# A change to a kernel

A Trainium2 kernel in raw Bass. Each change is traced through the code before it is run; then its result is given, and at the end why.

## The inputs

From the reference program:

~~~python
D_MODEL = 2048
BATCH = 1
SEQ = 256
DEPTH = 1
N_MIXERS = 4
GROUP_WIDTH = D_MODEL // N_MIXERS
GDN_HEADS = 4
GDN_HEAD_DIM = GROUP_WIDTH // GDN_HEADS
MLSTM_HEADS = 4
MLSTM_HEAD_DIM = GROUP_WIDTH // MLSTM_HEADS
RGLRU_BLOCKS = 4
RGLRU_BLOCK_DIM = GROUP_WIDTH // RGLRU_BLOCKS
RGLRU_C = 8.0
RWKV_HEAD_DIM = 64
RWKV_HEADS = GROUP_WIDTH // RWKV_HEAD_DIM
RWKV_DECAY_LORA = 64
RWKV_A_LORA = 64
RWKV_GATE_LORA = 128
CONV_WIDTH = 4
CHUNK = 64
FFN_HIDDEN = -(-8 * D_MODEL // (3 * 256)) * 256
NORM_EPS = 1e-6
RWKV_LN_EPS = 64e-5
GDN_COLS = 4 * GROUP_WIDTH + 2 * GDN_HEADS
MLSTM_COLS = 4 * GROUP_WIDTH + 2 * MLSTM_HEADS
RGLRU_COLS = 2 * GROUP_WIDTH
RWKV_COLS = 3 * GROUP_WIDTH + RWKV_DECAY_LORA + RWKV_A_LORA + RWKV_GATE_LORA
IN_COLS = GDN_COLS + MLSTM_COLS + RGLRU_COLS + RWKV_COLS
MIXER_SPLITS = [GDN_COLS, GDN_COLS + MLSTM_COLS, GDN_COLS + MLSTM_COLS + RGLRU_COLS]
_first_inputs = first_inputs
_narrow_inputs = first_inputs
MEM_LEN = 256
def setup_inputs(seed=0):
    out = dict(first_inputs(seed))
    for name, value in second_inputs(seed + 1).items():
        if name != "x":
            out[name + "_2"] = value
    return out
def setup_inputs(seed=0):
    import zlib
    import numpy as np
    out = dict(_drawn_inputs(seed))
    spreads = {}
    factors = {'mem_2': 8.0,
     'norm_in_g_2': 8.0,
     'norm_mem_g_2': 8.0,
     'w_in_2': 8.0,
     'w_mem_kv_2': 8.0,
     'w_proj_a_2': 8.0,
     'w_proj_b_2': 8.0,
     'w_proj_m_2': 8.0,
     'w_out_2': 8.0}
    for name, (base, spread) in spreads.items():
        noise = np.random.default_rng([zlib.crc32(name.encode()), seed]).standard_normal(out[name].shape)
        drawn = base * np.exp(spread * noise) if base else spread * noise
        out[name] = __import__('jax').numpy.asarray(drawn.astype(out[name].dtype))
    for name, factor in factors.items():
        out[name] = (out[name] * factor).astype(out[name].dtype)
    return out
~~~

## The kernel

This version passes the check below. Parts that the changes do not touch are left out, as marked.

~~~python
from collections import namedtuple
from contextlib import ExitStack
from functools import partial
import numpy as np
import concourse.bass as bass
from concourse import mybir
ALU = mybir.AluOpType
ACT = mybir.ActivationFunctionType
F32 = mybir.dt.float32
F32R = mybir.dt.float32r
AX_X = mybir.AxisListType.X
MUL, ADD, SUB, MAX, MIN, BYP = ALU.mult, ALU.add, ALU.subtract, ALU.max, ALU.min, ALU.bypass
D = 2048
T = 256
FFN = 5632
NG = FFN // 512
NRAW = 3
NSPL = 4
LEAD = 4
LATE = {256: 2, 512: 1}
LAM = float(np.exp(-0.5))
C_ID, C_ONE, C_BD, C_SI, C_SS, C_BSS, C_BSI, C_M1, C_M1T = range(9)
C_LV = 9
NCM = C_LV + 6
C_TRI, C_UP, C_TRI4, C_MOD4, C_TRI16, C_MOD16 = range(6)
def constants():
    i = np.arange(128)
    r, c = i[:, None], i[None, :]
    bd = (r // 64) == (c // 64)
    m = [r == c, np.ones((128, 128)), bd, r <= c, r < c, bd & (r < c), bd & (r <= c),
         (r // 2 == c // 2) & (r > c), (r // 2 == c // 2) & (r < c)]
    for b in (2, 4, 8, 16, 32, 64):
        m.append((r // (2 * b) == c // (2 * b)) & (r // b > c // b))
    msk = np.concatenate([x.astype(np.float32) for x in m], 1)
    rst = np.ones((128, 256), np.float32)
    rst[:, ::64] = 0.0
    rst2 = np.ones((128, 256), np.float32)
    rst2[0:64, ::128] = 0.0
    sg = np.zeros((128, 8), np.float32)
    sg[:, 0] = 1.0
    sg[96:, 0] = -1.0
    sg[:, 1] = -1.0
# ... lines 43 to 61 left out
def layouts(I):
    def by_dim(a):
        return np.ascontiguousarray(a.T.reshape(16, 128, T).transpose(1, 0, 2))
    tab, at = np.zeros((128, 3 * 128), np.float32), [0, 0]
    for it in PARAMS:
        if it is None:
            at = [at[0] + 1, 0]
            continue
# ... lines 70 to 78 left out
    return {"x_dim": by_dim(I["x"][0]), "mem_dim": by_dim(I["mem_2"][0]), "params": tab, "heads": head,
# ... lines 80 to 83 left out
    def tick(self, *name):
        self.n += 1
        if name:
            assert self.value.setdefault(name, self.n) == self.n, name
        return self.sem, 1
    def at(self, *name):
        return self.sem, self.value[name]
    def now(self):
        return self.sem, self.n
class Guess(Mark):
    def at(self, *name):
        return self.sem, self.value.get(name, 1)
class Ring:
    def __init__(self, tiles):
        self.tiles, self.n, self.place, self.order, self.empty = tiles, 0, {}, [], {}
    def take(self, *name):
        n = len(self.tiles)
        self.place[name] = self.n % n
        before = self.order[self.n - n] if self.n >= n else None
        self.order.append(name)
        self.n += 1
        return self.tiles[self.place[name]], self.empty.get(before)
    def of(self, *name):
        return self.tiles[self.place[name]]
    def free(self, mark, *name):
        self.empty[name] = mark
# ... lines 110 to 266 left out
def program(nc, I, out):
    ctx = ExitStack()
    with ctx:
# ... lines 270 to 295 left out
        def mask(k):
            return cm[:, 128 * k:128 * (k + 1)]
# ... lines 298 to 312 left out
        def ts(tt):
            return slice(128 * tt, 128 * tt + 128)
        ident, ones = mask(C_ID), mask(C_ONE)
# ... lines 316 to 318 left out
        def ps3(b, a):
            return b[:, :].rearrange("p (a b) -> p a b", a=a)
# ... lines 321 to 351 left out
        SC = (RU + 14 * RW_ + 7) // 8 * 8
# ... lines 353 to 403 left out
        pcol, at = {}, [0, 0]
# ... lines 405 to 527 left out
        def tensor(e, S, ring, lane):
# ... lines 529 to 531 left out
            rw_p, rw_a, rw_v, ml_p, ml_a, ml_v = (S[n] for n in ("rw_p", "rw_a", "rw_v", "ml_p", "ml_a", "ml_v"))
# ... lines 533 to 535 left out
            def take(*name):
                b, empty = ring.take(*name)
                if empty:
                    e.wait_ge(*empty)
                return b
# ... lines 541 to 660 left out
            def scan(L):
# ... lines 662 to 670 left out
                m1(b[0:4, T:2 * T], ident[:, 96:100], gc, False).then_inc(*gt_p.tick("mv"))
# ... lines 672 to 679 left out
                t.then_inc(*gt_p.tick("col"))
# ... lines 681 to 729 left out
            def invert_heads(mp, mv, ma, key, GT, X, XTr, T1, levels, pace):
# ... lines 731 to 736 left out
                for lv in range(levels):
# ... lines 738 to 748 left out
                    banks = [take(*key, step, lv, c) for c in range(2)]
                    for k, par, c in order:
                        if step == "m2":
                            t = m1(packed4(banks[c], b)[half(c ^ par), k, :, :], XT_(k, par, c),
                                   every(T_(k, par, c).unsqueeze(1), b, 0)[:, 0, :, :], k == 0)
                        else:
                            t = m1(packed(banks[c], c, b)[:, 4 * par + k, :, :], T_(k, par, c),
                                   every(XT_(k, par, c).unsqueeze(1), b, 1)[:, 0, :, :], k == 0 and par == 0)
                        done(t, k, par, c, step, lv)
                    yield pace
            def join(mp, mv, key, GT, X, XTr, T1, pace):
                a, z = half(0), half(1)
                b = take(*key, "m1", "j")
# ... lines 762 to 766 left out
                b = take(*key, "m3", "j")
# ... lines 768 to 772 left out
            def sums(mp, ma, key, tiles, heads=1):
                b = take(*key, "s")
                ind = ones[:, 0:1] if heads == 1 else mask(C_BD)[:, 0:128:64]
                for k, tile in enumerate(tiles):
                    if k % 2 == 0:
                        e.wait_ge(*ma.at(*key, k))
                    for tt in range(2):
                        o = heads * (2 * k + tt)
                        for c in range(2):
                            t = m1(b[half(c), o:o + heads], tile[:, 128 * tt + 64 * c:128 * tt + 64 * c + 64], ind, k == 0 and tt == 0)
                t.then_inc(*mp.tick(*key, "s"))
            def spread(mp, mv, key, n, col, heads=1):
                e.wait_ge(*mv.at(*key, "r"))
                for k in range(0, n, 2):
                    b = take(*key, "b", k)
                    for j in range(2):
                        for tt in range(2):
                            o = heads * (2 * (k + j) + tt)
                            if heads == 1:
                                t = e.transpose(b[:, 256 * j + 128 * tt:256 * j + 128 * tt + 128], col[:, o:o + 1].broadcast_to([128, 128]),
                                                ident)
                                continue
                            for h in range(heads):
                                q = slice(128 // heads * h, 128 // heads * (h + 1))
                                t = m1(b[q, 256 * j + 128 * tt:256 * j + 128 * tt + 128],
                                       col[:, o + h:o + h + 1].broadcast_to([128, 128 // heads]), ident, j == 0 and tt == 0)
                    t.then_inc(*mp.tick(*key, "b", k))
            def rwkv(L):
                bd = mask(C_BD)
                L.upto("w3")
                for _ in range(4):
                    yield 2.5
                g2, w2 = v2(SGo, 512), w2s[:, :]
                e.wait_ge(s_w2, 48)
                e.wait_ge(*rw_a.at("sig"))
                for m in range(0, 4, 2):
                    b = take("rw", "g2", m)
                    for j in range(2):
# ... lines 811 to 813 left out
                for hh in range(2):
                    u3 = lambda k: v3(SC + 512 * k, 2, T)
                    R_, K_, V_ = (wU[:, 4 * q + 2 * hh:4 * q + 2 * hh + 2, 1:] for q in range(3))
                    Wi, Wp, kk, Bt = (u3(k) for k in (2, 3, 4, 5))
                    banks = [take("rw", hh, "lora", q) for q in range(2)]
                    for j in range(2):
                        for q in range(2):
                            t = m1(banks[q][:, 256 * j:256 * j + 256], w2[half(q), ts(2 * hh + j)], wU[half(q), 12, 1:], j == 0)
                            if j:
                                t.then_inc(*rw_p.tick(hh, "lora", q))
                    tok3 = [v3(SC + 512 * (8 + k), 2, T) for k in range(3)]
                    At, Kt, Rt = Wp, Wi, R_
                    def by_token(n, src):
                        turn(rw_p, (hh, "tok", n), [src[:, m, ts(tt)] for tt in range(2) for m in range(2)])
                    e.wait_ge(*rw_v.at("sh", 11 if hh else 9))
                    by_token(0, V_)
                    yield 3 + hh
                    sums(rw_p, rw_a, (hh, "kk"), [u3(7)[:, k, :] for k in range(2)], 2)
                    yield 3 + hh
                    b = take("rw", hh, "bon")
                    e.wait_ge(*rw_v.at(hh, "rk"))
                    m1(b[:, :], bd, u3(6), True).then_inc(*rw_p.tick(hh, "bon"))
                    spread(rw_p, rw_v, (hh, "kk"), 2, col_rw, 2)
                    yield 4 + 4 * hh
                    e.wait_ge(*rw_v.at(hh, "Bt"))
                    by_token(1, Bt)
                    e.wait_ge(*rw_v.at(hh, "Kt"))
                    by_token(2, Kt)
# ... lines 842 to 847 left out
                    def product(name, lh, rh):
                        banks = [take("rw", hh, name, par) for par in range(2)]
# ... lines 850 to 857 left out
                    def within(name, lh, rh, cross=False):
                        banks = [take("rw", hh, name, par) for par in range(2)]
                        for m in range(2):
                            for tt in range(2):
                                n = 2 * m + tt
                                for par in range(2):
                                    for c in range(2):
                                        s = slice(64 * (2 * tt + c), 64 * (2 * tt + c) + 64)
# ... lines 866 to 876 left out
                    banks = [take("rw", hh, "NV", c) for c in range(2)]
                    e.wait_ge(*rw_a.at(hh, "tok", 2))
# ... lines 879 to 891 left out
                    for c in range(4):
# ... lines 893 to 904 left out
                        b = take("rw", hh, "Z", c)
                        if c:
                            e.wait_ge(*rw_v.at(hh, "rhs", c))
                        else:
                            e.wait_ge(*rw_a.at(hh, "NV", 1))
# ... lines 910 to 917 left out
                        b = take("rw", hh, "S", c)
                        e.wait_ge(*rw_a.at(hh, "Z", c))
# ... lines 920 to 928 left out
                    Y = u3(15)
                    e.wait_ge(*rw_a.at(hh, "Z", 3))
                    banks = [take("rw", hh, "Y", par) for par in range(2)]
# ... lines 932 to 936 left out
                                mm(banks[par][half(par), ts(n)], Vk[:, tt, h:h + 64], RK[par][:, n, :], n == 0, False)
                            for par in range(2):
                                m1(banks[par][half(par), ts(n)], Z[:, 4 * par + n, :], RBv[par][:, n, :], False)
                    for m in range(2):
                        for c in range(1, 4):
                            for par in range(2):
                                q = half(par)
                                t = m1(banks[par][q, 256 * m + 64 * c:256 * m + 64 * c + 64], Sc[c][q, m, :],
                                       Rt[q, m, 64 * c:64 * c + 64], False)
                                if m and c == 3:
                                    t.then_inc(*rw_p.tick(hh, "Y", par))
                    yield 2
                    b = take("rw", hh, "mu")
                    e.wait_ge(*rw_a.at(hh, "Y", 1))
                    m1(b[:, :], bd, Y, True).then_inc(*rw_p.tick(hh, "mu"))
                    yield 2
                    sums(rw_p, rw_a, (hh, "var"), [u3(0)[:, k, :] for k in range(2)], 2)
                    yield 2 + 2 * hh
                    spread(rw_p, rw_v, (hh, "var"), 2, col_rw, 2)
                    yield 4 + hh
            def mlstm(L):
                Q, K = mix[:, 0:4, :], mix[:, 8:12, :]
                for q in range(2):
                    while not L.done(f"m{q}"):
                        yield
                    for _ in range(5 + 2 * q):
                        yield
# ... lines 964 to 966 left out
                for h in range(4):
                    S_ = [v2(MU + 1024 * (h % 2) + 256 * s, 256 - 128 * s) for s in range(2)]
                    b = take("ml", "MB", h)
                    e.wait_ge(*gt_v.at("end"))
                    t = m1(b[:, 0:256], ident[:, h:h + 1].broadcast_to([128, 128]), grows[3], True)
                    if h == 0:
                        e.wait_ge(*gt_a.at("m"))
                        for tt in range(2):
                            t = m1(b[:, 256 + 4 * tt:260 + 4 * tt], grows[4][:, ts(tt)], ident[:, 0:4], False)
                    t.then_inc(*ml_p.tick("MB", h))
                    b = take("ml", "KQ", h)
# ... lines 978 to 982 left out
                    b = take("ml", "H", h)
# ... lines 984 to 1184 left out
            def attB(L):
                L.upto("kb2", 10)
                e.wait_ge(*drain_a.at("kb2", "T", 1))
                heads = []
# ... lines 1189 to 1199 left out
        def scalar(e, S, ring, lane):
# ... lines 1201 to 1203 left out
            rw_p, rw_a, rw_v, ml_p, ml_a, ml_v = (S[n] for n in ("rw_p", "rw_a", "rw_v", "ml_p", "ml_a", "ml_v"))
# ... lines 1205 to 1209 left out
            def high_first(n):
                e.wait_ge(s_first[n], 16)
                e.copy(ringH[:, 0, w_parts[n]], raw[:, 0, w_parts[n]]).then_inc(*(hi.tick(0) if n == 2 else hi.tick("first", n)))
            def high(h):
# ... lines 1214 to 1217 left out
                e.copy(ringH[:, h % NSPL, 0:nh * cols], raw[:, u % NRAW, h0 * cols:(h0 + nh) * cols]).then_inc(*hi.tick(h))
            def drain(B):
# ... lines 1220 to 1255 left out
                if B.mode == "M":
                    e.copy(rows_of_pair(tag), PP[B.n % 2][:, :, 0:T]).then_inc(*drain_a.tick(tag))
# ... lines 1258 to 1279 left out
            def square(x, q, b, sums, to, *name):
                if st_a.n:
                    e.wait_ge(*st_a.now())
                act(to, x[:, b, 512 * q:512 * q + 512], ACT.Square, accum_out=sums[:, b, q:q + 1]).then_inc(*st_a.tick(*name, q, b))
# ... lines 1284 to 1289 left out
            def high_h(g):
                if g >= 2:
                    e.wait_ge(*use.at(half_end[f"d{g - 2}.3"] - 1))
                for b in range(2):
                    d = 4 * (g % 2) + 2 * b
                    e.wait_ge(*tr_p.at("h", g, b))
                    e.copy(hS[:, d:d + 2, 0, :], ps3(ring.of("h", g, b), 2)).then_inc(*drain_a.tick("h", g, b))
            def high_crossed(g):
# ... lines 1298 to 1301 left out
                for tt in range(2):
                    e.copy(hS[:, d:d + 4, 0, ts(tt)].rearrange("p k (i c) -> p i k c", c=32), by_quarter(hT, tt)).then_inc(
# ... lines 1304 to 1312 left out
            def place_rope(tag):
                q = int(tag[-1])
                for tt in range(2):
                    e.wait_ge(*tr_p.at("rope", tag, tt))
                    e.copy(roped[tag[:2]][:, 4 * q:4 * q + 4, ts(tt)], ps3(ring.of("rope", tag, tt), 4)).then_inc(
# ... lines 1318 to 1354 left out
            def norm(L):
# ... lines 1356 to 1361 left out
                e.copy(gateS[:, 0:2048], small[:, 127:128].broadcast_to([128, 2048])).then_inc(*gt_a.tick("z"))
# ... lines 1363 to 1367 left out
                e.copy(gH, wsm.rearrange("p k (g h) -> p k g h", g=4)).then_inc(*gt_a.tick("gh"))
                yield
                for h in range(2):
                    ks = slice(8 * h, 8 * h + 8)
                    act(sqs[:, ks, :], x_dim[:, ks, :], ACT.Square).then_inc(*nx_a.tick("sq", ks.stop))
# ... lines 1373 to 1409 left out
            def squares_of_memory(L):
                for n in range(4):
# ... lines 1412 to 1415 left out
                    act(memk, memk, ACT.Square, accum_out=small[:, o:o + 1]).then_inc(*me_a.tick("ss", n))
# ... lines 1417 to 1431 left out
            def rwkv(L):
# ... lines 1433 to 1436 left out
                act(wU[0:64, 12, 1:], wU[0:64, 12, 1:], ACT.Tanh).then_inc(*rw_a.tick("th"))
                e.wait_ge(*rw_v.at("sh", 13))
                act(wU[:, 13, 1:], wU[:, 13, 1:], ACT.Sigmoid).then_inc(*rw_a.tick("sig"))
# ... lines 1440 to 1442 left out
                for m in range(0, 4, 2):
                    e.wait_ge(*rw_p.at("g2", m))
                    e.copy(yw[:, m:m + 2, :], ps3(ring.of("rw", "g2", m), 2)).then_inc(*rw_a.tick("g2", m))
                    ring.free(rw_a.now(), "rw", "g2", m)
                yield
                for hh in range(2):
                    u3 = lambda k: v3(SC + 512 * k, 2, T)
# ... lines 1450 to 1454 left out
                    act(u3(7), kk, ACT.Square).then_inc(*rw_a.tick(hh, "kk", 0))
                    for q in range(2):
                        b = ring.of("rw", hh, "lora", q)
# ... lines 1458 to 1461 left out
                        t.then_inc(*rw_a.tick(hh, "lo", q))
                        ring.free(rw_a.now(), "rw", hh, "lora", q)
                    yield
                    e.wait_ge(*rw_v.at(hh, "c"))
                    act(W_, c_, ACT.Exp, scale=-LAM).then_inc(*rw_a.tick(hh, "W"))
                    act(Wi, c_, ACT.Exp, scale=LAM).then_inc(*rw_a.tick(hh, "Wi"))
                    e.wait_ge(*rw_v.at(hh, "wp0"))
                    act(Wp, Wp, ACT.Exp, scale=-LAM).then_inc(*rw_a.tick(hh, "Wp"))
                    tok3 = [v3(SC + 512 * (8 + k), 4, 128) for k in range(3)]
                    def by_token(n):
                        e.wait_ge(*rw_p.at(hh, "tok", n))
                        e.copy(tok3[n], ps3(ring.of(hh, "tok", n), 4)).then_inc(*rw_a.tick(hh, "tok", n))
                        ring.free(rw_a.now(), hh, "tok", n)
                    by_token(0)
                    square_roots(rw_v, rw_a, (hh, "kk"), col_rw)
                    yield
                    yield
                    by_token(1)
                    by_token(2)
                    for _ in range(4):
                        yield
                    for c in range(2):
                        e.wait_ge(*rw_p.at(hh, "NV", c))
                        e.copy(v2(SC + 512 * 6, 512)[half(c), :], ring.of("rw", hh, "NV", c)[half(c), :]).then_inc(
                            *rw_a.tick(hh, "NV", c))
                        ring.free(rw_a.now(), "rw", hh, "NV", c)
                    yield
                    yield from others(11)
                    Z, Y = v3(SC + 512 * 14, 8, 64), u3(15)
                    for c in range(4):
# ... lines 1492 to 1494 left out
                        e.wait_ge(*rw_p.at(hh, "Z", c))
                        e.copy(Z.rearrange("p (a m t) e -> p a m t e", a=2, m=2)[p, :, :, c // 2, :],
                               ring.of("rw", hh, "Z", c)[p, 0:256].rearrange("p (a m e) -> p a m e", a=2, m=2)).then_inc(
                            *rw_a.tick(hh, "Z", c))
                        ring.free(rw_a.now(), "rw", hh, "Z", c)
                        yield
                        if c < 3:
                            yield
                    for par in range(2):
                        q = half(par)
                        e.wait_ge(*rw_p.at(hh, "Y", par))
                        e.copy(Y[q, :, :], ring.of("rw", hh, "Y", par)[q, :].rearrange("p (m t) -> p m t", m=2)).then_inc(
                            *rw_a.tick(hh, "Y", par))
                        ring.free(rw_a.now(), "rw", hh, "Y", par)
                    yield
                    e.wait_ge(*rw_v.at(hh, "mu"))
                    act(u3(0), u3(15), ACT.Square).then_inc(*rw_a.tick(hh, "var", 0))
                    yield
                    square_roots(rw_v, rw_a, (hh, "var"), col_rw)
                    yield
                    yield
            def conv(L, tag, src, n, pname, k0, dst, ma, mv, name, silu=True, per=2):
                for k in range(n):
                    act(dst[:, k, :], src[:, k, 0:T], *((ACT.Copy,) if silu else (ACT.Identity, pc("rglru_conv_b", k0 + k))),
                        scale=pc(pname, k0 + k)).then_inc(*ma.tick(*name, "tap", k))
                for k in range(n):
                    if silu:
                        e.wait_ge(*mv.at(*name, k))
# ... lines 1523 to 1525 left out
            def head_norm(name, pairs, col, ma, mv):
                for k, (src, tmp) in enumerate(pairs):
                    act(tmp, src, ACT.Square).then_inc(*ma.tick(*name, 2 * k))
                square_roots(mv, ma, name, col)
            def mlstm(L):
# ... lines 1531 to 1545 left out
                for h in range(4):
# ... lines 1547 to 1549 left out
                    if h == 0:
                        e.copy(low_m.rearrange("p (h t) -> p h t", t=2),
                               ring.of("ml", "MB", h)[:, 256:264].rearrange("p (t h) -> p h t", t=2)).then_inc(*ml_a.tick("lm"))
                    e.copy(v2(MU + 1024 * (h % 2) + 512, T), ring.of("ml", "MB", h)[:, 0:T]).then_inc(*ml_a.tick("E", h))
# ... lines 1554 to 1564 left out
            def gdn(L):
# ... lines 1566 to 1569 left out
                for q in range(3):
# ... lines 1571 to 1574 left out
                    if q < 2:
                        e.wait_ge(*gd_a.at("cv", q, 3))
                        for k in (0, 2):
                            act(u4(4 + 2 * q)[:, k:k + 2, :], cd[:, 4 * q + k:4 * q + k + 2, :], ACT.Square).then_inc(
# ... lines 1579 to 1583 left out
                for dst, name in ((Vt[:, 0:4, :], ("vt", 0)), (Vt[:, 4:8, :], ("vt", 1)), (Kt, ("kt",))):
                    e.wait_ge(*gd_p.at(*name))
                    e.copy(dst, ps3(ring.of(*name), 4)).then_inc(*gd_a.tick(*name))
# ... lines 1587 to 1590 left out
                for dst, name in ((Gb, "gb"), (Bb, "bb")):
                    for h in range(0, 4, 2):
                        e.wait_ge(*gd_p.at(name, h))
                        e.copy(dst[:, h:h + 2, :], ps3(ring.of(name, h), 2)).then_inc(*gd_a.tick(name, h))
# ... lines 1595 to 1613 left out
                for ch in range(2):
                    e.wait_ge(*gd_p.at("vn", ch))
                    e.copy(v3(SC + 1024 * 6 + 512 * ch, 4, 128), ps3(ring.of("gd", "vn", ch), 4)).then_inc(*gd_a.tick("vn", ch))
# ... lines 1617 to 1629 left out
            def gelu(L):
# ... lines 1631 to 1633 left out
                act(GA, mix[:, 8:12, :], ACT.Square).then_inc(*rg_a.tick("sq"))
# ... lines 1635 to 1638 left out
            def rglru(L):
# ... lines 1640 to 1643 left out
                for hf in range(2):
# ... lines 1645 to 1667 left out
                    act(Rr, Aa, ACT.Square).then_inc(*rg_a.tick(hf, "t"))
# ... lines 1669 to 1673 left out
            def split(name, dst, src, ks, ready):
                def go(L):
                    for k in ks:
                        ready(k)
                        e.copy(dst[:, k, 0, :], src(k)).then_inc(*sp_a.tick(name, k))
# ... lines 1679 to 1709 left out
            def ysplit(n):
                def go(L):
                    e.wait_ge(*at_v.at(("B", 3, 1), "o"))
                    e.wait_ge(s_over[f"ys.{n}"], 128)
                    for tt in range(2):
                        rows = yS[:, 4 * n:4 * n + 4, 0, ts(tt)].rearrange("p k (i c) -> p i k c", c=32)
                        e.copy(rows, by_quarter(ys_of[n], tt)).then_inc(*sp_a.tick("ys", n, tt))
                    yield
                return go
            def mgsplit(L):
                e.wait_ge(*use.at(half_end["s3.2"] - 1))
                for n in range(3):
                    e.wait_ge(s_over[f"mg.{n}"], 128)
                    for tt in range(2):
                        rows = nS[:, 4 * n:4 * n + 4, 0, ts(tt)].rearrange("p k (i c) -> p i k c", c=32)
                        e.copy(rows, by_quarter(mg[:, :, 512 * n:512 * n + 512], tt)).then_inc(*sp_a.tick("mg", n, tt))
                        yield
            def pair_split(name, dst, k0, k1):
                def go(L):
                    for k in range(k0, k1, 2):
                        e.wait_ge(*tr_p.at(name, k))
                        e.copy(dst[:, k:k + 2, 0, :], ps3(ring.of(name, k), 2)).then_inc(*sp_a.tick(name, k))
# ... lines 1732 to 1748 left out
            def turned(c, n):
                for a in range(0, n, 4):
                    m1 = min(a + 4, n)
                    e.wait_ge(*at_p.at(c, "t", a))
                    e.copy(PT[:, 128 * a:128 * m1], ring.of(c, "t", a)[:, 0:128 * (m1 - a)]).then_inc(*at_a.tick(c, "t", a))
# ... lines 1754 to 1794 left out
        def vector(e, S, ring, lane):
# ... lines 1796 to 1798 left out
            rw_p, rw_a, rw_v, ml_p, ml_a, ml_v = (S[n] for n in ("rw_p", "rw_a", "rw_v", "ml_p", "ml_a", "ml_v"))
# ... lines 1800 to 1802 left out
            tt2, tsc, stt = e.tensor_tensor, e.tensor_scalar, e.scalar_tensor_tensor
# ... lines 1804 to 1816 left out
            def drain(B):
                tag, what, bk = B.tag, kind[B.tag], PS[2 * (B.n % 2):2 * (B.n % 2) + 2]
                if B.mode == "M":
                    e.wait_ge(*drain_a.at(tag))
                    rows = rows_of_pair(tag)
                    tt2(rows, rows, PP[B.n % 2][:, :, T:2 * T], ADD).then_inc(*drain_v.tick(tag))
# ... lines 1823 to 1825 left out
                for b in range(2):
# ... lines 1827 to 1833 left out
                    elif what == "p":
# ... lines 1835 to 1841 left out
                        if br:
                            own(drain_v)
                            tt2(m_, m_, prd, ADD).then_inc(*drain_v.tick(*(("mg", n, b) if br == 2 else ())))
                    elif what in roped:
                        rope(tag, b, bk[b])
                    else:
# ... lines 1848 to 1857 left out
                        tt2(x, x, bk[b][:, :], ADD).then_inc(*drain_v.tick(*name))
# ... lines 1859 to 1891 left out
            def mean(mv, name, last, sums, dst, eps):
                e.wait_ge(*st_a.at(*last))
                e.tensor_reduce(dst, sums, AX_X, ADD).then_inc(*mv.tick())
                own(mv)
                tsc(dst, dst, 1.0 / D, eps, MUL, ADD).then_inc(*mv.tick(*name))
            def rope(tag, tt, ps):
# ... lines 1898 to 1906 left out
                tt2(t_, x, cos_.unsqueeze(1).unsqueeze(1).broadcast_to([128, 4, 2, 64]), MUL).then_inc(*drain_v.tick())
                stt(out=r_[:, :, 0, :], in0=x[:, :, 1, :], scalar=-1.0, in1=bc(sin_, 4), op0=MUL, op1=MUL).then_inc(*drain_v.tick())
                tt2(r_[:, :, 1, :], x[:, :, 0, :], bc(sin_, 4), MUL).then_inc(*drain_v.tick(*name))
                own(drain_v)
                tt2(ropeT[:, tt, :], ropeT[:, tt, :], ropeR[:, tt, :], ADD).then_inc(*drain_v.tick("rope", tag, tt))
# ... lines 1912 to 1914 left out
            def unit(i):
# ... lines 1916 to 1936 left out
                if s.pos == 4 and s.block.n and blocks[s.block.n - 1].tag == f"fu{NG - 1}":
                    g = NG - 1
                    for b in range(2):
                        d = 4 * (g % 2) + 2 * b
                        e.wait_ge(*drain_a.at("h", g, b))
                        tt2(hS[:, d:d + 2, 1, :], ps3(ring.of("h", g, b), 2), hS[:, d:d + 2, 0, :].bitcast(F32), SUB).then_inc(
# ... lines 1943 to 1956 left out
            def folded(*widths):
                for n in widths:
                    own(nx_v)
                    tt2(sqs[:, 0:n, :], sqs[:, 0:n, :], sqs[:, n:2 * n, :], ADD).then_inc(*nx_v.tick(*(("sum",) if n == 1 else ())))
            def norm(L):
                e.wait_ge(*pool.at("small"))
                e.tensor_copy(gateS[:, 2048:4096], small[:, 127:128].broadcast_to([128, 2048])).then_inc(*gt_v.tick("z"))
# ... lines 1964 to 1976 left out
            def scan(L):
# ... lines 1978 to 1981 left out
                tsc(rxb, ring.of("nx", "r")[:, 0:T], 1.0 / D, 1e-6, MUL, ADD).then_inc(*nx_v.tick())
                tsc(rx, ring.of("nx", "r")[:, T:T + 2], 1.0 / D, 1e-6, MUL, ADD).then_inc(*nx_v.tick("ms"))
# ... lines 1984 to 1997 left out
                tsc(zr, zr, small[:, 0:1], csg[:, 0:1], ADD, MUL).then_inc(*gt_v.tick("zr"))
# ... lines 1999 to 2001 left out
                stt(out=e_, in0=zr, scalar=0.0, in1=gc, op0=MAX, op1=ADD).then_inc(*gt_v.tick())
# ... lines 2003 to 2006 left out
                e.tensor_tensor_scan(gc, crst[:, 256:512], e_, 0.0, MUL, ADD).then_inc(*gt_v.tick("scan"))
# ... lines 2008 to 2021 left out
                e.wait_ge(*gt_p.at("col"))
                e.tensor_copy(gcol[:, :, :].rearrange("p t (n h) -> p (t n) h", n=3),
                              ring.of("gt", "col")[:, 0:96].rearrange("p (q c) -> p q c", c=16)[:, :, 0:4]).then_inc(
# ... lines 2025 to 2028 left out
                stt(out=m_[0:4, :], in0=m_[0:4, :], scalar=-1.0, in1=zr[0:4, :], op0=MUL, op1=SUB).then_inc(*gt_v.tick())
                own(gt_v)
                tsc(m_[0:4, :], m_[0:4, :], 88.0, None, MIN).then_inc(*gt_v.tick("mm"))
                e.tensor_copy(e_[0:4, :], zr[0:4, :]).then_inc(*gt_v.tick("end"))
                yield
            def lam(L):
# ... lines 2035 to 2037 left out
                tsc(Sv, Eq, 2.0, None, ADD).then_inc(*rg_v.tick())
# ... lines 2039 to 2047 left out
                for k in (17, 15, 13, 11, 9, 7, 5, 3, 1):
                    tt2(Pq, Pq, S2, MUL).then_inc(*rg_v.tick())
                    own(rg_v)
                    tsc(Pq, Pq, 1.0 / k, None, ADD).then_inc(*rg_v.tick())
# ... lines 2052 to 2054 left out
                stt(out=Pq, in0=Sv, scalar=2.0, in1=Pq, op0=MUL, op1=MUL).then_inc(*rg_v.tick())
                tsc(Hq, lam, -1.0, 0.0, MUL, MAX).then_inc(*rg_v.tick())
                own(rg_v)
                tt2(Pq, Hq, Pq, ADD).then_inc(*rg_v.tick())
# ... lines 2059 to 2066 left out
            def square(L):
# ... lines 2068 to 2070 left out
                tt2(rm, small[:, 116:118], small[:, 112:114], ADD).then_inc(*me_v.tick())
                own(me_v)
                tsc(rm, rm, 1.0 / D, 1e-6, MUL, ADD).then_inc(*me_v.tick("ms"))
# ... lines 2074 to 2163 left out
                e.tensor_copy(T1[z, :, a], ring.of(*key, "m1", "j")[z, :].rearrange("p (n j) -> p n j", n=8)).then_inc(
                    *mv.tick(*key, "t1", "j"))
# ... lines 2166 to 2172 left out
            def one_over_root(mp, ma, mv, key, col, scale, eps):
                w = col.shape[-1]
                e.wait_ge(*mp.at(*key, "s"))
                tsc(col, ring.of(*key, "s")[:, 0:w], scale, eps, MUL, ADD).then_inc(*mv.tick(*key, "sums"))
                ring.free(mv.now(), *key, "s")
                e.wait_ge(*ma.at(*key, "root"))
                e.reciprocal(col, col).then_inc(*mv.tick(*key, "r"))
            def rwkv(L):
# ... lines 2181 to 2188 left out
                def shift(k, to):
# ... lines 2190 to 2192 left out
                    for j in range(2):
                        stt(out=wU[:, k + j, 1:], in0=to[:, j, :], scalar=pc("rwkv_mu", k + j), in1=wU[:, k + j, 1:], op0=MUL,
                            op1=ADD).then_inc(*rw_v.tick("sh", k + j))
# ... lines 2196 to 2200 left out
                for hh in range(2):
                    u3 = lambda k: v3(SC + 512 * k, 2, T)
                    R_, K_, V_ = (wU[:, 4 * q + 2 * hh:4 * q + 2 * hh + 2, 1:] for q in range(3))
# ... lines 2204 to 2211 left out
                    e.wait_ge(*rw_a.at(hh, "lo", 0))
# ... lines 2213 to 2218 left out
                    e.wait_ge(*rw_a.at(hh, "lo", 1))
# ... lines 2220 to 2224 left out
                    stt(out=K_, in0=u3(6), scalar=1.0, in1=K_, op0=ADD, op1=MUL).then_inc(*rw_v.tick())
# ... lines 2226 to 2233 left out
                    tt2(kk, kk, ps3(ring.of(hh, "kk", "b", 0), 2), MUL).then_inc(*rw_v.tick())
# ... lines 2235 to 2237 left out
                    e.wait_ge(*rw_a.at(hh, "Wp"))
# ... lines 2239 to 2242 left out
                    stt(out=Wp, in0=kk, scalar=-1.0, in1=Wp, op0=MUL, op1=MUL).then_inc(*rw_v.tick(hh, "At"))
# ... lines 2244 to 2249 left out
                    tt2(bon, ps3(ring.of("rw", hh, "bon"), 2), V_, MUL).then_inc(*rw_v.tick())
# ... lines 2251 to 2281 left out
                    product("RK", RK, C_BSI, 1.0)
# ... lines 2283 to 2287 left out
                    product("RB", RBv, C_BSI, 1.0)
# ... lines 2289 to 2291 left out
                    for c in range(4):
                        tt, p0 = c // 2, 64 * (c % 2)
                        p = slice(p0, p0 + 64)
                        nvv, rv = (y.rearrange("p (a m t) e -> p a m t e", a=2, m=2)[p, :, :, tt, :] for y in (NV, rhs))
                        if c:
                            for par in range(2):
                                e.wait_ge(*rw_p.at(hh, "rhs", c, par))
                                b = ring.of("rw", hh, "rhs", c, par)
                                tt2(rv[:, par, :, :], b[p, 0:128].rearrange("p (m e) -> p m e", m=2), nvv[:, par, :, :],
                                    ADD).then_inc(*rw_v.tick(*((hh, "rhs", c) if par else ())))
                                ring.free(rw_v.now(), "rw", hh, "rhs", c, par)
# ... lines 2303 to 2306 left out
                        bv = ring.of("rw", hh, "S", c)[:, 0:128].rearrange("p (m e) -> p m e", m=2)
                        wcv = wc[:, :, c:c + 1].broadcast_to([128, 2, 64])
                        e.wait_ge(*rw_p.at(hh, "S", c))
                        if c:
                            tt2(tmpS, bv, Sc[c], ADD).then_inc(*rw_v.tick())
                            ring.free(rw_v.now(), "rw", hh, "S", c)
                            own(rw_v)
                            tt2(Sc[c + 1], tmpS, wcv, MUL).then_inc(*rw_v.tick(hh, "S", c))
                        else:
                            tt2(Sc[1], bv, wcv, MUL).then_inc(*rw_v.tick(hh, "S", c))
                            ring.free(rw_v.now(), "rw", hh, "S", c)
                        yield
                    Y = u3(15)
                    def later(k):
                        if hh == 0:
                            own(rw_v)
                            shift(k, u3(4))
                    yield
                    e.wait_ge(*rw_p.at(hh, "mu"))
                    stt(out=Y, in0=ps3(ring.of("rw", hh, "mu"), 2), scalar=-1.0 / 64, in1=Y, op0=MUL, op1=ADD).then_inc(
                        *rw_v.tick(hh, "mu"))
                    ring.free(rw_v.now(), "rw", hh, "mu")
                    later(2)
                    yield
                    one_over_root(rw_p, rw_a, rw_v, (hh, "var"), col_rw, 1.0 / 64, 64e-5)
                    later(6)
                    yield
                    e.wait_ge(*rw_p.at(hh, "var", "b", 0))
                    tt2(Y, Y, ps3(ring.of(hh, "var", "b", 0), 2), MUL).then_inc(*rw_v.tick())
                    ring.free(rw_v.now(), hh, "var", "b", 0)
                    own(rw_v)
                    for j in range(2):
                        t = stt(out=Y[:, j, :], in0=Y[:, j, :], scalar=pc("rwkv_ln_w", 2 * hh + j), in1=bon[:, j, :], op0=MUL, op1=ADD)
                    t.then_inc(*rw_v.tick())
                    own(rw_v)
                    ms = slice(2 * hh, 2 * hh + 2)
                    tt2(yw[:, ms, :], yw[:, ms, :], Y, MUL).then_inc(*rw_v.tick(hh, "yw"))
                    later(10)
                    yield
            def conv(src, n, pname, stride, k0, dst, ma, mv, name, per=2):
                for k in range(n):
                    e.wait_ge(*ma.at(*name, "tap", k))
                    for j in range(1, 4):
                        t = stt(out=dst[:, k, :], in0=src[:, k, j:j + T], scalar=pc(pname, stride * j + k0 + k), in1=dst[:, k, :],
                                op0=MUL, op1=ADD)
# ... lines 2352 to 2357 left out
            def mlstm(L):
# ... lines 2359 to 2371 left out
                for h in range(4):
# ... lines 2373 to 2380 left out
                    tt2(S_[:, 256:384], S_[:, 256:384], mask(C_SI), MUL).then_inc(*ml_v.tick())
# ... lines 2382 to 2397 left out
                    stt(out=d, in0=d, scalar=-1.0, in1=d, op0=MUL, op1=MAX).then_inc(*ml_v.tick())
# ... lines 2399 to 2408 left out
                stt(out=col_ml, in0=ring.of("mlnrm", "s")[:, 0:8], scalar=1.0 / 128, in1=den, op0=MUL, op1=MUL).then_inc(*ml_v.tick())
                ring.free(ml_v.now(), "mlnrm", "s")
                own(ml_v)
                tsc(col_ml, col_ml, 1e-6, None, ADD).then_inc(*ml_v.tick("mlnrm", "sums"))
# ... lines 2413 to 2426 left out
            def gdn(L):
# ... lines 2428 to 2439 left out
                for k in range(0, 8, 2):
                    b = ring.of("qk", "b", k)
                    e.wait_ge(*gd_p.at("qk", "b", k))
                    if k < 4:
                        stt(out=Q[:, k:k + 2, :], in0=cd[:, k:k + 2, :], scalar=128.0 ** -0.5, in1=ps3(b, 2), op0=MUL, op1=MUL).then_inc(
                            *gd_v.tick())
                    else:
                        tt2(K[:, k - 4:k - 2, :], cd[:, k:k + 2, :], ps3(b, 2), MUL).then_inc(*gd_v.tick(*(("K",) if k == 6 else ())))
# ... lines 2448 to 2460 left out
                tt2(D8, D8, bc(mask(C_SI), 8), MUL).then_inc(*gd_v.tick("D"))
# ... lines 2462 to 2467 left out
                for w, dst in enumerate((G8, A8)):
                    for g in range(2):
# ... lines 2470 to 2474 left out
                        tt2(dst[:, s, :], ps3(ring.of("gd", "ga", w, g), 4), (D8 if w else DB)[:, s, :], MUL).then_inc(*gd_v.tick())
# ... lines 2476 to 2493 left out
                for ch in range(2):
# ... lines 2495 to 2507 left out
                    if ch == 0:
                        e.wait_ge(*gd_p.at("S"))
                        e.tensor_copy(Sx, ps3(ring.of("gd", "S"), 4)).then_inc(*gd_v.tick("S"))
# ... lines 2511 to 2513 left out
                for g in range(2):
                    e.wait_ge(*gd_p.at("O", g))
                    e.tensor_copy(O[:, 2 * g:2 * g + 2, :], ps3(ring.of("gd", "O", g), 2)).then_inc(*gd_v.tick("O", g))
# ... lines 2517 to 2533 left out
            def gelu(L):
                GA, g = v3(MU, 4, T), mix[:, 8:12, :]
                e.wait_ge(*rg_a.at("sq"))
                stt(out=GA, in0=GA, scalar=1.0 / 0.044715, in1=g, op0=ADD, op1=MUL).then_inc(*rg_v.tick("gl"))
                yield
                e.wait_ge(*rg_a.at("th"))
                stt(out=GA, in0=GA, scalar=1.0, in1=g, op0=ADD, op1=MUL).then_inc(*rg_v.tick("ge"))
                yield
            def rglru(L):
# ... lines 2543 to 2547 left out
                for hf in range(2):
# ... lines 2549 to 2553 left out
                    stt(out=Th, in0=Rr, scalar=1.0, in1=Th, op0=ADD, op1=MUL).then_inc(*rg_v.tick())
# ... lines 2555 to 2558 left out
                    stt(out=Rr, in0=Th, scalar=1e-34, in1=Rr, op0=ALU.is_gt, op1=MUL).then_inc(*rg_v.tick())
# ... lines 2560 to 2568 left out
                    stt(out=mix[:, 8 + 2 * hf:10 + 2 * hf, :], in0=GA[:, s2, :], scalar=0.5, in1=Th, op0=MUL, op1=MUL).then_inc(
# ... lines 2570 to 2583 left out
            def stat2(L):
# ... lines 2585 to 2594 left out
                tsc(r2, r2, 1e-6, None, ADD).then_inc(*st_v.tick("x2b", "sums"))
# ... lines 2596 to 2637 left out
            def pair_split(name, dst, k0, k1):
                def go(L):
                    for k in range(k0, k1, 2):
                        e.wait_ge(*sp_a.at(name, k))
                        tt2(dst[:, k:k + 2, 1, :], ps3(ring.of(name, k), 2), dst[:, k:k + 2, 0, :].bitcast(F32), SUB).then_inc(
# ... lines 2643 to 2673 left out
            def weigh(c, masks, o, scale):
# ... lines 2675 to 2678 left out
                stt(out=o, in0=b[:, 0:o.shape[-1]], scalar=s_[:, 2:3], in1=o, op0=MUL, op1=MUL).then_inc(*at_v.tick(c, "o"))
# ... lines 2680 to 2719 left out
        def gpsimd(e, S, ring, lane):
# ... lines 2721 to 2771 left out
            def begin(L):
# ... lines 2773 to 2776 left out
                e.dma_start(small[:, 0:2], I["heads"]).then_inc(s_h, 16)
# ... lines 2778 to 2794 left out
            def gdn(L):
# ... lines 2796 to 2805 left out
                e.tensor_tensor(DB, DB, bc(mask(C_SS), 8), MUL).then_inc(*pool.tick())
# ... lines 2807 to 2829 left out
            def gains(L):
                e.wait_ge(*gd_v.at("end"))
                e.dma_start(gfb, I["final_norm"].rearrange("(a n) -> a n", a=1).broadcast_to([128, D])).then_inc(s_gf, 16)
# ... lines 2833 to 2862 left out
            def xc(L):
# ... lines 2864 to 2867 left out
                e.dma_start(gnb, I["norm_final_g_2"].rearrange("(a n) -> a n", a=1).broadcast_to([128, D])).then_inc(s_gn, 16)
# ... lines 2869 to 2983 left out
        ring = Ring(PS[4:8])
# ... lines 2985 to 3029 left out
~~~

## The check

Each version is built for the chip and then run in the instruction-level simulator with its race detector on. The run must end, and the outputs must be finite and agree with the reference within bounds. A version can fail by a data race, a semaphore race, a deadlock, NaN or inf, wrong values, a read of memory that it has not written, or a refusal by the build. The simulator fills memory that was never written with NaN and refuses most reads of bytes that still belong to an earlier tile.

## Change 1, to the kernel above

~~~diff
--- before.py
+++ after.py
@@ -788,14 +788,8 @@
                     for j in range(2):
                         for tt in range(2):
                             o = heads * (2 * (k + j) + tt)
-                            if heads == 1:
-                                t = e.transpose(b[:, 256 * j + 128 * tt:256 * j + 128 * tt + 128], col[:, o:o + 1].broadcast_to([128, 128]),
-                                                ident)
-                                continue
-                            for h in range(heads):
-                                q = slice(128 // heads * h, 128 // heads * (h + 1))
-                                t = m1(b[q, 256 * j + 128 * tt:256 * j + 128 * tt + 128],
-                                       col[:, o + h:o + h + 1].broadcast_to([128, 128 // heads]), ident, j == 0 and tt == 0)
+                            t = e.transpose(b[:, 256 * j + 128 * tt:256 * j + 128 * tt + 128],
+                                            col[:, o:o + heads].unsqueeze(2).broadcast_to([128, heads, 128 // heads]), ident)
                     t.then_inc(*mp.tick(*key, "b", k))
             def rwkv(L):
                 bd = mask(C_BD)
~~~

### Trace

1. The diff has one hunk, in `spread` on the TensorE stream. It removes the `heads == 1` branch and the per-head `m1` loop, and issues one `e.transpose` per (j, tt). The output is `b[:, 256*j+128*tt : +128]` on all 128 partitions of a bank from `Ring(PS[4:8])`. The input is `col[:, o:o+heads].unsqueeze(2).broadcast_to([128, heads, 128 // heads])`. The ring key `(*key, "b", k)` and the tick `mp.tick(*key, "b", k)` are unchanged.

2. Waits and ticks. The removed block holds no `wait_ge`. `e.wait_ge(*mv.at(*key, "r"))` and the wait inside `take` stay ahead of the first write to the bank. The tick still sits on the last instruction `t`, once per k, so the counts of `rw_p` keep their values. The reader `tt2(kk, kk, ps3(ring.of(hh, "kk", "b", 0), 2), MUL)` has its wait left out. For "var" the wait is printed: `e.wait_ge(*rw_p.at(hh, "var", "b", 0))`. The Trainium skill, "TensorE: Matmul & The Clock Gate", states that matmuls start and end in program order and that a transpose is a matmul, so a tick on the last one covers the first three.

3. Case heads = 1. The input becomes [128, 1, 128] with step 0 in the last dim, against [128, 128] before. The elements are the same: column o repeated 128 times. The middle dim has count 1, so one real free dim remains. The call sites with heads = 1 are left out.

4. Case heads = 2, indices. The calls are `spread(rw_p, rw_v, (hh, "kk"), 2, col_rw, 2)` and the same with "var": n = 2, so only k = 0 runs.
- j=0, tt=0: o=0, columns 0:2, output 0:128.
- j=0, tt=1: o=2, columns 2:4, output 128:256.
- j=1, tt=0: o=4, columns 4:6, output 256:384.
- j=1, tt=1: o=6, columns 6:8, output 384:512.
The old loop read `o + h` for h = 0, 1, the same columns 0 to 7. Are they written first? `sums` fills `b[half(c), o:o + heads]` for o = 0, 2, 4, 6. `one_over_root` writes `col` whole with `tsc`, then `e.reciprocal(col, col)` ticks "r", which `spread` waits on. No new bytes are read.

5. Values. The old code computed, for head h, out[64h + m, t] = sum over p of col[p, o+h] · ident[p, t] = col[t, o+h]. The new input, flattened, has in[p, f] = col[p, o + f // 64]. Its transpose gives out[f, t] = col[t, o + f // 64]. Partitions 0 to 63 take head 0 and partitions 64 to 127 take head 1, exactly as before.

6. PSUM written-bits. Formerly `j == 0 and tt == 0` started the bank once per half, and later matmuls overwrote where the bits were clear. Could a transpose now add onto stale bank contents? That depends on the flag the builder gives a transpose, which the printed lines do not show. The Trainium skill, "PSUM — Partial Sum Buffer", notes that four 128×128 transposes packed in one bank, each with the first flag, are sound because nothing accumulates. The four column ranges of step 4 are disjoint and fill 512 fp32, one 2 KiB bank. No accumulation group is left open in this bank.

7. Bank conflicts. All four transposes use the full 128 rows, so they are one row tile. Other engines touch the bank only after the tick, and the next owner waits on `ring.free(rw_v.now(), hh, "var", "b", 0)`.

8. Operand legality. The data and `ident` are in SBUF and the output is in PSUM; the dtype of `col_rw` is left out. The new thing is the access pattern for heads = 2: [partition, 128], [1, 2], [0, 64]. These two free dims cannot merge into one step and count: step 1 over 2, then step 0 over 64. Which port reads it? The skill gives a transpose as `in.T @ identity`, which matches `lhsT.T @ rhs` with the data as the stationary operand, loaded by LDWEIGHTS. The same page describes Fast Weight Load, for a full 128-column non-fp32 weight, as four chunks of 32 columns with a single column step, and mentions a 3-D weight pattern only for fp8 DoubleRow. Every stationary operand whose position is plain in the printed lines, such as `ident[:, h:h + 1].broadcast_to([128, 128])` or `tile[:, ...64 columns]`, has one free dim. The removed code split the work at precisely this point, one `m1` per head with a single-step operand, and kept the transpose for heads = 1 only. The Trainium skill does not say outright whether a two-step stationary pattern is accepted, so this suspicion stays open: no printed line closes it.

9. Weighing. Synchronization, indices, values and bank use close in steps 2 to 7. The one open point is the [128, 2, 64] stationary operand with no single column step, issued 16 times from the four `rwkv` calls. It is independent of schedule and would be met when the kernel is built, before any simulation. If accepted, step 5 shows the results would be right. The forecast is a refusal by the build, with a pass as the second outcome.

Verdict before the run: the build refuses it (chance of passing: 40 in 100).

### Result

The version was refused by the build.

~~~text
AssertionError: matmul: the stationary operand (lhsT) lowers to [[128, 128], [1, 2], [0, 64]], which must be a [K, M] pattern with exactly one free dimension (got 3 dims including the partition dim); slice or rearrange lhsT so its free dims merge (the compiler back end: "RHS AP can only have one free dimension")
  line 170, in both: for pace in f:
  line 140, in stage: for pace in self.parts[name](self) if name in self.parts else ():
  line 830, in rwkv: spread(rw_p, rw_v, (hh, "kk"), 2, col_rw, 2)
  line 791, in spread: t = e.transpose(b[:, 256 * j + 128 * tt:256 * j + 128 * tt + 128],
~~~

## Why change 1 failed

Another version passed the same check. Against the failing version (the hunks that bear on the fault; 6 others are left out):

~~~diff
--- before.py
+++ after.py
@@ -788,8 +788,14 @@
                     for j in range(2):
                         for tt in range(2):
                             o = heads * (2 * (k + j) + tt)
-                            t = e.transpose(b[:, 256 * j + 128 * tt:256 * j + 128 * tt + 128],
-                                            col[:, o:o + heads].unsqueeze(2).broadcast_to([128, heads, 128 // heads]), ident)
+                            if heads == 1:
+                                t = e.transpose(b[:, 256 * j + 128 * tt:256 * j + 128 * tt + 128], col[:, o:o + 1].broadcast_to([128, 128]),
+                                                ident)
+                                continue
+                            for h in range(heads):
+                                q = slice(128 // heads * h, 128 // heads * (h + 1))
+                                t = m1(b[q, 256 * j + 128 * tt:256 * j + 128 * tt + 128],
+                                       col[:, o + h:o + h + 1].broadcast_to([128, 128 // heads]), ident, j == 0 and tt == 0)
                     t.then_inc(*mp.tick(*key, "b", k))
             def rwkv(L):
                 bd = mask(C_BD)
~~~

The build stops in `spread`, called from `rwkv` as `spread(rw_p, rw_v, (hh, "kk"), 2, col_rw, 2)`. The rule comes from the message: the stationary operand (lhsT) of a matmul must be a [K, M] pattern with exactly one free dimension. `e.transpose` passes its data operand as lhsT, as the message shows by printing that operand's pattern.

With `heads` = 2, `col[:, o:o + heads].unsqueeze(2).broadcast_to([128, heads, 128 // heads])` lowers to `[[128, 128], [1, 2], [0, 64]]`: 128 partitions, then step 1 over 2 columns, then step 0 over 64 copies. The 128 elements run as offsets 0 (64 times) and 1 (64 times), which no single step and count can express. The pattern keeps 3 dims and the assertion fires on the first such transpose.

The passing version restores the old lines of `spread`. The transpose stays for `heads == 1`, where `col[:, o:o + 1].broadcast_to([128, 128])` has one free dimension of step 0. For two heads, each `m1` takes `col[:, o + h:o + h + 1].broadcast_to([128, 128 // heads])`, a [128, 64] operand with one free dimension, and writes partitions `q`. This is a cure: the illegal operand is no longer formed.

On a chip. The build refuses this version, so no program exists and nothing reaches a chip.

The trace in hindsight. The forecast was right. Step 8 decided it: it wrote the free dims as "[1, 2], [0, 64]", as the message prints them, and placed the data on the stationary side. The result settles the doubt left open there: outside fp8 DoubleRow, a stationary operand with two free dimensions that do not merge is refused. Step 8 inferred that rule from the shape of the removed code rather than from a stated rule. Step 3 (whether the count-1 dim merges for `heads` = 1, call sites left out) and the values of step 5 are not run. Step 2 relied on a left-out wait for the "kk" reader.

To carry over. When a change merges per-head matmuls into one transpose or matmul, write out the [step, count] pairs of the stationary operand, which for `e.transpose` is the data. A slice of several columns broadcast along a new axis leaves two free dimensions that do not merge, and for the stationary operand (lhsT), outside fp8 DoubleRow, the build accepts only one.
